# A change to a kernel

A Trainium2 kernel in raw Bass. Each change is traced through the code before it is run; then its result is given, and at the end why.

## The inputs

From the reference program:

~~~python
D_MODEL = 1024
BATCH = 1
SEQ = 256
DEPTH = 2
CHUNK = 64
Q_BLOCK = 128
MEM_LEN = 256
A_HEADS = 8
A_HEAD_DIM = 64
A_LEFT_CHUNKS = 8
A_BAND = (A_LEFT_CHUNKS + 1) * CHUNK
A_REL_MIN = -(CHUNK - 1)
A_REL_MAX = 256
A_REL_SIZE = A_REL_MAX - A_REL_MIN + 1
B_HEADS = 8
B_Q_LORA = 384
B_KV_LORA = 256
B_NOPE = 64
B_ROPE = 32
B_V = 64
ROPE_BASE = 10000.0
C_HEADS = 8
C_HEAD_DIM = 64
N_BRANCHES = 3
BRANCH_WIDTH = 512
A_COLS = 3 * A_HEADS * A_HEAD_DIM
B_COLS = B_Q_LORA + B_KV_LORA + B_ROPE
C_COLS = 3 * C_HEADS * C_HEAD_DIM
GATE_COLS = N_BRANCHES * D_MODEL
IN_COLS = A_COLS + B_COLS + C_COLS + C_HEADS + GATE_COLS
XA_HEADS = 4
XA_HEAD_DIM = 128
FFN_HIDDEN = ((8 * D_MODEL // 3 + 255) // 256) * 256
LN_EPS = 1e-5
RMS_EPS = 1e-6
CTX_LEN = 256
GRID_W = 64
A_WIDTH = 512
A_GROUPS = 4
CHUNK_2 = 128
B_QK_DIM = 64
B_V_DIM = 2 * B_QK_DIM
B_WIDTH = B_HEADS * B_V_DIM
QK_COLS = 2 * B_HEADS * B_QK_DIM
ROPE_THETA = 10000.0
C_WIDTH = 512
CONV_W = 3
N_BRANCH = 3
A_U = 0
def setup_inputs(seed=0):
    out = dict(first_inputs(seed))
    for name, value in second_inputs(seed + 1).items():
        if name != "x":
            out[name + "_2"] = value
    return out
def setup_inputs(seed=0):
    import zlib
    import numpy as np
    out = dict(_drawn_inputs(seed))
    spreads = {}
    factors = {'b_gate': 8.0,
     'b_q_norm': 8.0,
     'b_kv_norm': 8.0,
     'norm1_g_2': 4.497,
     'norm2_g_2': 18.791,
     'sgu_ln_g_2': 49.944,
     'sgu_b_2': 49.648,
     'q_norm_g_2': 29.551,
     'k_norm_g_2': 34.774,
     'lam_q1_2': 3.299,
     'lam_k1_2': 200.0,
     'lam_q2_2': 6.346,
     'lam_k2_2': 200.0,
     'subln_g_2': 200.0,
     'ffn_conv_b_2': 20.447}
    for name, (base, spread) in spreads.items():
        noise = np.random.default_rng([zlib.crc32(name.encode()), seed]).standard_normal(out[name].shape)
        drawn = base * np.exp(spread * noise) if base else spread * noise
        out[name] = __import__('jax').numpy.asarray(drawn.astype(out[name].dtype))
    for name, factor in factors.items():
        out[name] = (out[name] * factor).astype(out[name].dtype)
    return out
~~~

## The kernel

This version passes the check below. Parts that the changes do not touch are left out, as marked.

~~~python
from collections import Counter
from contextlib import ExitStack
import numpy as np
import concourse.bass as bass
from concourse import mybir
F32, F32R, I32, BF16 = mybir.dt.float32, mybir.dt.float32r, mybir.dt.int32, mybir.dt.bfloat16
ALU, ACT, AX = mybir.AluOpType, mybir.ActivationFunctionType, mybir.AxisListType
P, D, T, L = 128, 1024, 256, 2
KD = D // P
CH = 512
SLOTS, RAWS, UNIT = 4, 7, 1024
FFN = 2816
NCH = FFN // 256
LN_EPS, RMS_EPS = 1e-5, 1e-6
ALPHA = (2 * L) ** 0.25
# ... lines 16 to 29 left out
C1 = dict(ident=0, ones=128, chunk=256, causal=640, invf=1024, sign=1025, quarter=1026, turn=1027, pick=1028, both=1028 + 2 * TURN)
NC1 = C1["both"] + NH
C2 = dict(cos=0, sin=128, turn=256)
# ... lines 33 to 39 left out
X_FIRST, LN_ROWS, NORMAL = 32, 32, 40
# ... lines 41 to 59 left out
def ffn_units(chunk, unit, gu, down):
# ... lines 61 to 64 left out
    def down_rows(c):
        unit(down, [(c, 0)], D)
# ... lines 67 to 77 left out
def stream(v):
# ... lines 79 to 101 left out
    def wide(w, kn, k=0):
        for j in range(k, k + kn):
            unit(w, [(j, 0)], D)
# ... lines 105 to 108 left out
    paired = {n: v[n].reshape(L, D, 2, NCH, 256).swapaxes(2, 3).reshape(L, D, 2 * FFN) for n in ("ffn_w_gu", "ffn_up_2")}
    for l in range(L):
# ... lines 111 to 121 left out
        uq = np.concatenate([uq, uq[..., 80:96], uq[..., 64:80]], -1).reshape(QL, D)
# ... lines 123 to 129 left out
        for kind, n, d in LATE + LAST:
            if kind == "gate":
                chunk(w_in, GATE_COL + n * D + d * CH)
# ... lines 133 to 170 left out
    def by_heads(w):
        qk = w[:, QK_COL:V_COL].reshape(D, 2, 2, NH, 64).swapaxes(2, 3)[..., ROTATED].reshape(D, V_COL - QK_COL)
        return np.concatenate([w[:, :QK_COL], qk, w[:, V_COL:]], -1)
    def second(l):
        w_in = by_heads(v["w_in_2"][l])
        branch = (v["w_br_a_2"][l], v["w_br_b_2"][l], v["w_br_c_2"][l])
        def gate(n, d):
            chunk(w_in, GATE2_COL + n * D + d * CH)
# ... lines 179 to 195 left out
    for l in range(L):
# ... lines 197 to 202 left out
class Count:
    def __init__(self):
        self.seen = Counter()
    def next(self, sem, n=1, view=""):
        self.seen[(sem.name, view)] += n
        return self.seen[(sem.name, view)]
    def ahead(self, sem, n=1, view=""):
        return self.seen[(sem.name, view)] + n
    def skip(self, sem, n=1, view=""):
        self.seen[(sem.name, view)] += n
# ... lines 213 to 218 left out
def build(nc, a, split, n_first):
# ... lines 220 to 222 left out
    with ExitStack() as ctx:
# ... lines 224 to 238 left out
        par1_all, par2_all = sb("par1_all", L * NP1), sb("par2_all", L * NP2)
        mods_all, mod = sb("mods_all", L * 48 * 2), [sb(f"mod{i}", 48) for i in range(2)]
# ... lines 241 to 250 left out
        aux = ctx.enter_context(nc.psum_tensor("aux", [P, 4, CH], F32))
# ... lines 252 to 266 left out
        ln_inverse = sem("ln_inverse")
        normal_ready = sem("normal_ready")
        normal_turned = sem("normal_turned")
# ... lines 270 to 370 left out
        def half(h):
            return slice(h * 4 * T, (h + 1) * 4 * T)
# ... lines 373 to 394 left out
        def qk_table(c, sine, tt):
            o = C2["turn"] + 256 * (c // 2) + 128 * sine + 64 * tt
# ... lines 397 to 427 left out
        def quarter(q):
            return slice(q * CH, (q + 1) * CH)
        x_first, ln_rows, normal = zt(X_FIRST, 8), zt(LN_ROWS, 8), zt(NORMAL, 8)
        def token_piece(buf, tt, h):
            return buf[:, tt * D + h * CH:tt * D + (h + 1) * CH]
# ... lines 433 to 443 left out
        def token_scale(tt):
            return small[:, 50 + tt:51 + tt]
        def token_shift(tt):
            return small[:, 52 + tt:53 + tt]
# ... lines 448 to 486 left out
        def _(pe):
# ... lines 488 to 515 left out
            def feature_units(p, kn=KD, kper=2, base=0, src=None, width=CH, tiles=((0, P), (P, P), (2 * P, P), (3 * P, P)), fresh=(),
# ... lines 517 to 519 left out
                for k0 in range(0, kn, kper):
                    wh, wl, low = next_unit(not head or k0)
                    runs = [(k,) for k in range(k0, k0 + kper)] if len(fresh) == KD else [range(k0, k0 + kper)]
                    for i, ks in enumerate(runs):
                        if len(fresh) == KD and ks == (0,):
                            pe.wait_ge(first_hi, t.next(first_hi))
                            for j, (c, w) in enumerate(tiles):
# ... lines 527 to 529 left out
                            for j, (c, w) in enumerate(tiles):
                                low_product(lin[0:w, p, j * T:(j + 1) * T], wl[:, c:c + w], tile(xh, base), False)
                            pe.wait_ge(inputs_ready, t.next(inputs_ready))
                            for j, (c, w) in enumerate(tiles):
                                low_product(lin[0:w, p, j * T:(j + 1) * T], wh[:, c:c + w], tile(xl, base), False)
                            continue
                        for k in ks:
# ... lines 537 to 540 left out
                            for j, (c, w) in enumerate(tiles):
# ... lines 542 to 546 left out
                        for k in ks:
                            for j, (c, w) in enumerate(tiles):
# ... lines 549 to 564 left out
            def token_units(p, src=None, after=(), fresh=(), kn=KD, base=0):
                xh, xl = src or (in_hi, in_lo)
                pe.wait_ge(lin_free[p], t.next(lin_free[p]))
                for k0 in range(0, kn, 2):
                    wh, wl, low = next_unit()
                    runs = [(k,) for k in (k0, k0 + 1)] if len(fresh) == KD else [(k0, k0 + 1)]
                    for i, ks in enumerate(runs):
                        if len(fresh) == KD and ks == (0,):
                            pe.wait_ge(first_hi, t.next(first_hi))
                            halves = [(lin[:, p, tt * CH:(tt + 1) * CH], slice(tt * P, (tt + 1) * P)) for tt in range(2)]
# ... lines 575 to 583 left out
                        for k in ks:
                            if k in fresh:
                                pe.wait_ge(inputs_ready, t.next(inputs_ready))
                            w = slice((k - k0) * CH, (k - k0 + 1) * CH)
                            for tt in range(2):
                                s = slice((base + k) * T + tt * P, (base + k) * T + (tt + 1) * P)
# ... lines 590 to 592 left out
                        for k in ks:
                            w = slice((k - k0) * CH, (k - k0 + 1) * CH)
                            for tt in range(2):
                                s = slice((base + k) * T + tt * P, (base + k) * T + (tt + 1) * P)
# ... lines 597 to 606 left out
                for j in range(KD):
                    high_product(out(j), wh[:, j * P:(j + 1) * P], tile(xh, k), tile(xl, k), k == 0 and j % 2 == 0)
                low_part(low)
                for j in range(KD):
                    mm = low_product(out(j), wl[:, j * P:(j + 1) * P], tile(xh, k), k == kn - 1)
                mm.then_inc(units_used, 1)
            def aux_tile(j):
                return aux[:, j // 2, (j % 2) * T:(j % 2 + 1) * T]
            def tokens(buf, k, tt):
                return buf[:, k * T + tt * P:k * T + (tt + 1) * P]
            def rows_unit(out, k, first, src):
                xh, xl = src
                wh, wl, low = next_unit()
                for tt in range(2):
                    for h in range(2):
                        token_high(out(tt, h), tokens(xh, k, tt), tokens(xl, k, tt), wh[:, h * CH:(h + 1) * CH], first)
                low_part(low)
                for tt in range(2):
                    for h in range(2):
                        mm = token_low(out(tt, h), tokens(xh, k, tt), wl[:, h * CH:(h + 1) * CH], False)
                mm.then_inc(units_used, 1)
            def last_rows(out, k, src):
                xh, xl = src
                units = next_unit(), next_unit()
                for tt in range(2):
                    for h, (wh, wl, low) in enumerate(units):
                        if tt == 0:
                            low_part(low)
                        for i in range(2):
                            w = slice(i * CH, (i + 1) * CH)
                            mm = token_product(out(tt, h), tokens(xh, k + i, tt), tokens(xl, k + i, tt), wh[:, w], wl[:, w], False, i == 1)
                        mm.then_inc(units_used if tt else tiles_done, 1)
            def first_rows(second_half):
                for k in range(KD - 2):
                    if k in (0, KD // 2):
                        pe.wait_ge(inputs_ready, t.next(inputs_ready))
                    rows_unit(rows_bank, k, k == 0, (in_hi, in_lo))
                    if k == 1:
                        second_half()
                last_rows(rows_bank, KD - 2, (in_hi, in_lo))
            def turn(tt, tiles):
                for k in tiles:
                    mm = pe.transpose(normal_tile(k)[:, tt * P:(tt + 1) * P], normal[:, tt * D + k * P:tt * D + (k + 1) * P], ident)
                return mm
            def turn_first():
# ... lines 652 to 660 stand in the diff
                low_part(low)
                for c in range(4):
                    for i in range(2):
                        w = slice(i * CH + c * P, i * CH + (c + 1) * P)
                        mm = product(out(4 * h + c), wh[:, w], wl[:, w], tile(xh, k + i), tile(xl, k + i), False, i == 1)
                    if c == 1:
                        mm.then_inc(tiles_done, 1)
                mm.then_inc(units_used, 1)
            def mixer_out(second_half):
                for k in range(KD - 2):
                    if k in (0, KD // 2):
                        pe.wait_ge(inputs_ready, t.next(inputs_ready))
                    wide_unit(aux_tile, k, KD, (in_hi, in_lo))
                    if k == 1:
                        second_half()
                for h in range(2):
                    last_blocks(aux_tile, KD - 2, h, (in_hi, in_lo))
            def group_squares(tiles, first, last, squared=sq_ready):
                for q in range(first, last):
                    pe.wait_ge(squared, t.next(squared))
                    for k in (2 * q, 2 * q + 1):
                        rows = slice(32 * (k % 4), 32 * (k % 4) + 32)
                        mm = pe.matmul(shares[rows, :], ones[:, 0:32], zt(tiles + k), start=(k < 4), stop=(k >= 4), skip_group_check=True)
                if last == 4:
                    mm.then_inc(shares_done, 1)
            def token_var(b):
                pe.wait_ge(shares_ready, t.next(shares_ready))
                for tt in range(2):
                    mm = pe.matmul(square_sums(b)[:, tt:tt + 1], share_copy[:, tt * P:(tt + 1) * P], share[:, :],
                                   start=(tt == 0), stop=True, skip_group_check=True)
                mm.then_inc(var_ready, 1)
            def spread_inverse(b):
                pe.wait_ge(inverse_ready, t.next(inverse_ready))
                for tt in range(2):
                    mm = pe.transpose(inverse_out(b)[:, tt * P:(tt + 1) * P], token_inverse[:, tt:tt + 1].to_broadcast([P, P]), ident)
                mm.then_inc(inverse_wide, 1)
            def gate_up(p, after=()):
                pe.wait_ge(lin_free[p], t.next(lin_free[p]))
                for k0 in (0, KD // 2):
                    wh, wl, low = next_unit()
                    blocks = [(k, up, slice((2 * (k - k0) + up) * P, (2 * (k - k0) + up + 1) * P)) for k in range(k0, k0 + KD // 2)
                              for up in range(2)]
                    for k, up, w in blocks:
                        pe.matmul(lin[:, p, up * CH:(up + 1) * CH], wh[:, w], in_both[:, :, k * T:(k + 1) * T],
                                  start=(k == 0), stop=(k == KD - 1), skip_group_check=True)
# ... lines 706 to 763 left out
            def pair_scores(p):
# ... lines 765 to 769 left out
                def one(g, tt):
# ... lines 771 to 773 left out
                    else:
                        r = slice(64 * (h % 2), 64 * (h % 2) + 64)
# ... lines 776 to 834 left out
            def first_fill():
                yield from token_units(0)
                yield from feature_units(1)
                yield from feature_units(0, kper=4, width=2 * P, tiles=((0, P), (P, P)))
# ... lines 839 to 844 left out
                for u in range(3):
                    wh, wl, low = next_unit()
                    low_part(low)
                    for s in range(2):
# ... lines 849 to 851 left out
                        for j in range(4):
                            w = slice(s * CH + j * P, s * CH + (j + 1) * P)
# ... lines 854 to 861 left out
                for k in range(2):
                    for tt in range(2):
                        s = slice((LATB + 3 + k) * T + tt * P, (LATB + 3 + k) * T + (tt + 1) * P)
# ... lines 865 to 872 left out
                for k in range(2):
                    for j in range(4):
                        w = slice(k * CH + j * P, k * CH + (j + 1) * P)
# ... lines 876 to 910 left out
            def first_layer(l, fill):
# ... lines 912 to 930 left out
                t.skip(mod_added, HEADS // TURN)
# ... lines 932 to 938 left out
                advance(keys, 2)
                turn_first()
                turn_second(0)
                turn_second(1)
                run(keys)
                values = token_units(1, (br_hi, br_lo))
                advance(values, 2)
                feature_chunk(0, fresh=TILES, after={0: lambda: turn_second(2), 1: lambda: turn_second(3)})
                advance(values, 1)
                memory_scores(0)
                memory_scores(1)
                fill = modulation_units(0)
                advance(fill, 1)
                run(values)
                advance(fill, 1)
                for h in range(4):
                    memory_transposes(h)
                    if h < 2:
                        memory_scores(h + 2)
                    advance(fill, XA_BEFORE_V[h])
                    if h == 0:
                        pe.wait_ge(xv_ready, t.next(xv_ready))
                    memory_values(h)
                    advance(fill, XA_BEFORE_T[h])
                unit_columns(late_columns)
                pe.wait_ge(lin_free[1], t.next(lin_free[1]))
                for k in range(2):
                    pe.wait_ge(y_lo_done, t.next(y_lo_done))
                    rows_unit(memory_bank, k, k == 0, (br_hi, br_lo))
                pe.wait_ge(y_lo_done, t.next(y_lo_done, 2))
                last_rows(memory_bank, 2, (br_hi, br_lo))
                fill = norm_with_modulation()
                last = l == L - 1
                ffn(columns_behind(fill), last, True)
                if last:
                    last_norm()
                else:
                    return norm_with_modulation()
            def columns_behind(fill):
                def between(q):
                    turn_second(q)
                    advance(fill, 1)
                return {0: lambda: between(2), 1: lambda: between(3), 2: unit_columns}
            def norm_with_modulation():
# ... lines 983 to 989 stand in the diff
            def last_norm():
                fill, units = modulation_units(), feature_units(0, fresh=QUARTERS)
                advance(fill, 3)
                advance(units, 1)
                turn_first()
                advance(units, 1)
                for q in range(4):
                    turn_second(q)
                advance(fill, 1)
                advance(units, 1)
                advance(fill, 4)
                advance(units, 1)
                unit_columns()
            def keep_busy(count):
                for _ in range(count):
                    pe.matmul(lin[:, 0, 0:CH].rearrange("p (n t) -> p n t", n=8), zero_w[:, 0:1].to_broadcast([P, P]),
                              zero_w[:, :].unsqueeze(1).to_broadcast([P, 8, 64]), start=True, stop=True, skip_group_check=True)
            def rms():
                def token_sums(k):
                    pe.wait_ge(sq_ready, t.next(sq_ready))
                    for tt in range(2):
                        mm = pe.matmul(square_sums(1)[:, tt:tt + 1], zt(MG + k)[:, tt * P:(tt + 1) * P], ones[:, 0:1],
                                       start=(k == 6 and tt == 0), stop=(k == 7), skip_group_check=True)
                    return mm
                for tiles in PARTS[:-2]:
                    pe.wait_ge(sq_ready, t.next(sq_ready))
                    for k in tiles:
                        rows = slice(32 * (k % 4), 32 * (k % 4) + 32)
                        mm = pe.matmul(shares[rows, :], ones[:, 0:32], zt(MG + k), start=(k < 4), stop=(k >= 2), skip_group_check=True)
                mm.then_inc(shares_done, 1)
                token_sums(6)
                pe.wait_ge(shares_ready, t.next(shares_ready))
                for tt in range(2):
                    pe.matmul(square_sums(1)[:, tt:tt + 1], share_copy[:, tt * P:(tt + 1) * P], share[:, :],
                              start=False, stop=False, skip_group_check=True)
                mm = token_sums(7)
                mm.then_inc(var_ready, 1)
                pe.wait_ge(lin_free[0], t.ahead(lin_free[0]))
                keep_busy(2)
                spread_inverse(0)
                keep_busy(3)
            def qk_transposes(c, free=None):
                pe.wait_ge(qk_turned, t.next(qk_turned))
                if free:
# ... lines 1034 to 1041 left out
                t.skip(qk_done)
# ... lines 1043 to 1062 left out
            def diff_values(n, kts):
# ... lines 1064 to 1073 left out
                if tt == 1:
                    t.skip(yb_taken)
# ... lines 1076 to 1087 left out
            def head_outputs(h):
# ... lines 1089 to 1099 left out
                t.skip(yb_taken)
# ... lines 1101 to 1168 left out
            for l in range(L):
# ... lines 1170 to 1182 left out
            for l in range(L):
                second_layer(4, True, normed_chunk if l else lambda: feature_chunk(0, fresh=TILES), l == 1)
        @block.scalar
        def _(act):
            t = Count()
            n = [0]
            def hi_part():
                i = n[0]
                n[0] += 1
                if i < n_units and split[i]:
                    s = order[i]
                    act.wait_ge(landed[i % RAWS], 16 * (i // RAWS + 1))
                    act.wait_ge(units_used, s + 1)
                    act.activation(whi[s % SLOTS][:, :], raw[i % RAWS][:, :], ACT.Copy).then_inc(hi_ready, 1)
            def hi_parts(count):
                for _ in range(count):
                    hi_part()
            def units_done(more=0):
                act.wait_ge(units_used, order[n[0] + more - SLOTS] + SLOTS)
            def units(count):
                for _ in range(count):
                    hi_part()
                    yield
            def evacuate(p, count, dst, src=None, func=ACT.Copy, scale=1.0, more=0):
                hi_parts(count)
                units_done(more)
                act.activation(dst, lin[:, p, :] if src is None else src, func, scale=scale).then_inc(lin_free[p], 1)
            def input_hi(dst, src):
                act.wait_ge(x_ready, t.next(x_ready))
                act.activation(dst, src, ACT.Copy).then_inc(x_hi, 1)
            def root(dst, src, done, scale, e):
                act.activation(dst, src, ACT.Sqrt, bias=eps[0:dst.shape[0], e:e + 1], scale=scale).then_inc(done, 1)
            def halves_hi(src):
                for h in range(2):
                    input_hi(in_hi[:, half(h)], src[:, half(h)])
            def quarter_hi(q, src):
                input_hi(in_hi[:, quarter(q)], src)
            def row_load(i):
                if i:
                    act.wait_ge(rows_used, i)
                act.dma_start(ln_rows, a["ln_rows"][i:i + 1, :].to_broadcast([P, 2 * D])).then_inc(rows_landed, 16)
            def token_root(tt):
                act.wait_ge(ln_var, t.next(ln_var))
                root(token_std[:, tt:tt + 1], token_moments(tt)[:, 1:2], ln_std, 1.0, 0)
            def normalise(tt, first, last):
                if first == 0:
                    act.wait_ge(ln_inverse, t.next(ln_inverse))
# ... lines 1230 to 1238 stand in the diff
            def norm_root(b, e):
                act.wait_ge(var_ready, t.next(var_ready))
                root(token_std, square_sums(b), std_ready, 1.0, e)
            def latent_square(q):
                act.activation(zt(MG + 2 * q, 2), x[:, quarter(q)], ACT.Square).then_inc(sq_ready, 1)
            def exps(g):
                act.wait_ge(maxed, t.next(maxed))
                for tt, s in enumerate(score(g)):
                    act.activation(s, s, ACT.Exp, bias=stat(g, "minus")[:, tt:tt + 1], scale=-1.0, accum_out=stat(g, "total")[:, tt:tt + 1])
                act.drain().then_inc(exp_done, 1)
            def transposed(n, e=0):
                act.wait_ge(trans_done, t.next(trans_done))
                act.activation(probs_tr(e)[:, 0:n], aux[:, 2 + e, 0:n], ACT.Copy).then_inc(pt_ready, 1)
            def output_hi(tile, count, b=3):
                act.wait_ge(pv_done, t.next(pv_done, count))
                act.activation(br_hi[:, tile * T:(tile + 1) * T], aux[:, b, 0:T], ACT.Copy).then_inc(y_hi, 1)
            def gate_loads(g):
                act.dma_start(gate_row[g % 2][:, :], a["gate_bias"][g:g + 1, :].to_broadcast([P, CH])).then_inc(row_landed[g % 2], 16)
            def gate(g, br, d):
                act.wait_ge(gate_sum, t.next(gate_sum))
                tile = zt(GATES + 8 * br + 4 * d, 4)
                act.activation(tile, tile, ACT.Sigmoid)
                act.drain().then_inc(gate_ready, 1)
                if g + 2 < 6 * L:
                    gate_loads(g + 2)
            def first_fill(l):
                yield from units(3)
                evacuate(0, 1, zt(AV, 4))
                act.drain().then_inc(a_v, 1)
                yield
                yield from units(3)
                evacuate(1, 1, zt(LAT, 4))
                yield
                yield from units(1)
                hi_part()
                units_done()
                act.activation(zt(LAT + 4, 2), lin[:, 0, 0:2 * T], ACT.Copy)
                act.drain()
                act.activation(zt(LSQ, 5), zt(LAT, 5), ACT.Square).then_inc(sq_ready, 1)
                yield
                hi_part()
                act.wait_ge(lat_ready, t.next(lat_ready))
                act.activation(q_st[:, 0:T], lin[:, 0, CH:CH + T], ACT.Sqrt, bias=eps[:, 1:2], scale=D / QL)
                root(q_st[:, T:2 * T], lin[:, 0, CH + T:CH + 2 * T], std_ready, D / KVL, 1)
# ... lines 1283 to 1288 left out
                evacuate(1, 1, zt(CQ, 4), scale=64 ** -0.5)
# ... lines 1290 to 1293 left out
                act.activation(e, e, ACT.Exp, scale=-1.0)
                act.drain()
                act.activation(e, e, ACT.Ln, bias=eps[0:NH, 2:3]).then_inc(f_log, 1)
# ... lines 1297 to 1300 left out
                act.activation(zt(BQ, 4)[0:64], lin[0:64, 0, :], ACT.Copy, scale=96 ** -0.5).then_inc(lin_free[0], 1)
# ... lines 1302 to 1304 left out
                act.activation(zt(BQ + 4, 4)[0:64], lin[0:64, 1, :], ACT.Copy, scale=96 ** -0.5).then_inc(lin_free[1], 1)
# ... lines 1306 to 1344 left out
            def first_layer(l):
                act.dma_start(zt(REL, 12), a["rel"][l * P:(l + 1) * P, :]).then_inc(bias_landed, 16)
                evacuate(0, 4, zt(AQ, 4), scale=64 ** -0.5)
# ... lines 1348 to 1379 left out
                normalise(0, 0, 4)
                token_root(1)
                normalise(1, 0, 4)
                hi_parts(2)
                normal_hi("ln_mix", l, 0)
                normal_hi("ln_mix", l, 1)
                hi_part()
                normal_hi("ln_mix", l, 2)
                normal_hi("ln_mix", l, 3)
# ... lines 1389 to 1391 left out
                normal_hi("ln_mix", l, 4)
                normal_hi("ln_mix", l, 5)
                hi_part()
                normal_hi("ln_mix", l, 6)
                normal_hi("ln_mix", l, 7)
                hi_parts(2)
                evacuate(0, 0, zt(XQ, 4), scale=128 ** -0.5, more=1)
                act.drain().then_inc(staged, 1)
                memory_heads()
                last = l == L - 1
                if last:
                    act.wait_ge(ctx_landed, t.next(ctx_landed, 16))
                for q in range(4):
                    if last:
                        act.activation(zt(MG + 2 * q, 2), context[:, quarter(q)], ACT.Square).then_inc(ctx_sq, 1)
                    hi_part()
                norm_with_modulation(l, "ln_xa")
                ffn(False, last)
                hi_parts(2)
                norm_with_modulation(l, "ln_ffn", not last)
            def memory_exps(h):
                act.wait_ge(maxed, t.next(maxed))
                for tt in range(2):
                    s = aux[:, h % 2, tt * T:(tt + 1) * T]
                    act.activation(s, s, ACT.Exp, bias=stat(h, "minus")[:, tt:tt + 1], accum_out=stat(h, "total")[:, tt:tt + 1])
                act.drain().then_inc(exp_done, 1)
            def memory_heads():
                act.preload_act_table(ACT.Exp)
                hi_parts(3)
                memory_exps(0)
                memory_exps(1)
                evacuate(1, 0, zt(XV, 4), more=1)
                act.drain().then_inc(xv_ready, 1)
                transposed(CH)
                memory_exps(2)
                output_hi(0, 1)
                transposed(CH)
                memory_exps(3)
                output_hi(1, 1)
                transposed(CH)
                hi_parts(6)
                output_hi(2, 1)
                transposed(CH)
                act.wait_ge(mod_used, n[0] - 1 - order[n[0] - 1])
                act.activation(ytok[:, 2 * P:3 * P], lin[:, 0, 0:P], ACT.Copy).then_inc(mod_row, 1)
                hi_part()
                output_hi(3, 1)
                hi_part()
            def norm_with_modulation(l, name, split=True):
                act.preload_act_table(ACT.Sqrt)
                hi_parts(3)
                token_root(0)
# ... lines 1444 to 1453 stand in the diff
                    normalise(1, 3, 4)
                    row_load(3 * l + ("ln_xa", "ln_ffn").index(name) + 1)
                    normal_hi(name, l, 4)
                    normal_hi(name, l, 5)
                    hi_parts(2)
                    normal_hi(name, l, 6)
                    normal_hi(name, l, 7)
                else:
                    normalise(1, 0, 4)
                    hi_parts(5)
                act.wait_ge(mod_used, n[0] - order[n[0]])
                act.activation(ytok[:, 2 * P:3 * P], lin[:, 1, 0:P], ACT.Copy).then_inc(mod_row, 1)
            def ffn(conv, context_norm=False):
                def first_tiles(units):
                    hi_parts(units)
                    if conv:
                        act.wait_ge(conv_out, t.next(conv_out))
                        src = zt(GB, 2)
                    else:
                        units_done()
                        src = lin[:, 0, 0:CH]
                    base = GB if conv else 0
                    act.activation(zt(base + 8, 2), src, ACT.Silu).then_inc(glu_ready, 1)
                    act.wait_ge(hid_f32, t.next(hid_f32))
                    act.activation(br_hi[:, 0:2 * T], zt(base + 12, 2), ACT.Copy).then_inc(hid_hi, 1)
                def hidden(c, units, behind=0):
                    p = (c + 1) % 2
                    hi_parts(units)
                    if conv:
                        act.wait_ge(conv_out, t.next(conv_out))
                    else:
                        act.wait_ge(halves_added, t.next(halves_added))
                    gate = lin[:, p, 0:T] if conv else summed(conv, c)[:, 0:T]
                    act.activation(silu_tile(conv, c), gate, ACT.Silu).then_inc(glu_ready, 1)
                    hi_parts(behind)
                    act.wait_ge(hid_f32, t.next(hid_f32))
                    act.activation(hidden_tile(br_hi, c), gated_tile(p), ACT.Copy).then_inc(hid_hi, 1)
                if context_norm:
                    hi_parts(4)
                    norm_root(0, 1)
                first_tiles(0 if context_norm else 4)
                early = 2 if conv else 0
                for c in range(2, HIDDEN - 1):
                    hidden(c, 3 if c > FIRST_DOWN else 2)
# ... lines 1498 to 1505 left out
            def modulated_hi(l, shift, k):
                act.wait_ge(x_ready, t.next(x_ready))
                act.activation(in_hi[:, k * T:(k + 1) * T], scaled_tile(k), ACT.Identity, bias=mod[l][:, shift + k:shift + k + 1]).then_inc(x_hi if k else first_hi, 1)
            def rms(l, x, shift, then=None):
                for tiles in PARTS:
                    act.wait_ge(resid2, t.next(resid2, len(tiles)))
                    s = slice(tiles[0] * T, (tiles[-1] + 1) * T)
                    act.activation(zt(MG + tiles[0], len(tiles)), x[:, s], ACT.Square).then_inc(sq_ready, 1)
# ... lines 1514 to 1534 left out
            def qk_out(c, rotate, side=None):
                act.wait_ge(qk_trans, t.next(qk_trans))
                dst = three(zt(Q2 + 4 * c, 4), 4) if c < 2 else key_tiles(c - 2, (0 if rotate else 1) if side is None else side)
                act.activation(dst, three(wide_aux(1 - c % 2), 4), ACT.Copy,
                               scale=1.0 if rotate else qk_gain[:, c // 2:c // 2 + 1]).then_inc(qk_done, 1)
            def diff_exps(n, kts):
                act.wait_ge(maxed, t.next(maxed))
                for m in range(2):
                    s = aux[:, m, 0:kts * P]
                    act.activation(s, s, ACT.Exp, bias=stat(n, "minus")[:, m:m + 1], accum_out=stat(n, "total")[:, m:m + 1])
                act.drain().then_inc(exp_done, 1)
            def head_exps(h):
                act.wait_ge(maxed, t.next(maxed))
                for tt in range(2):
                    for m in range(2):
                        s = aux[:, m, tt * T:(tt + 1) * T]
                        i = slice(2 * tt + m, 2 * tt + m + 1)
                        act.activation(s, s, ACT.Exp, bias=stat(h, "minus", 4)[:, i], accum_out=stat(h, "total", 4)[:, i])
# ... lines 1553 to 1577 left out
            def second_layer(l, x, kts, rotate, normed=None):
# ... lines 1579 to 1634 left out
                act.activation(head_root, small[:, 160:176], ACT.Sqrt, scale=2.0 ** -16).then_inc(yb_std, 1)
                hi_parts(3)
                gates_out(1, zt(GB, 4))
                for h in range(2):
                    act.wait_ge(yb_trans, t.next(yb_trans))
                    act.activation(br_hi[:, (4 + 4 * h) * T:(8 + 4 * h) * T], wide_aux(h), ACT.Copy,
                                   scale=small[:, 20:21]).then_inc(yb_hi, 1)
# ... lines 1642 to 1674 left out
            for l in range(L):
# ... lines 1676 to 1709 left out
        def _(dve):
# ... lines 1711 to 1741 left out
            def split_halves(src, scale=None, shift=None):
                for h in range(2):
                    if scale:
                        scale(h)
# ... lines 1746 to 1752 left out
            def quarters_done(first):
                dve.wait_ge(tiles_done, t.next(tiles_done))
                yield first
                chunk_done(1)
                yield first + 1
            def residual(src, free=None):
                for tt in range(2):
                    for h in range(2):
                        if tt:
                            chunk_done(1)
                        else:
                            dve.wait_ge(tiles_done, t.next(tiles_done))
                        xs = token_piece(x, tt, h)
                        i = dve.scalar_tensor_tensor(xs, xs, ALPHA, src(tt, h), ALU.mult, ALU.add)
                        if free and h:
                            i.then_inc(free[1 - tt], 1)
                        elif tt and h:
                            i.then_inc(resid_ready, 1)
                        settle()
                        if free and tt and h:
                            settle().then_inc(resid_ready, 1)
                        dve.bn_stats(piece_stats(tt, h), xs)
                        if tt and h == 0:
                            token_inverses(0)
                    settle()
                    dve.bn_aggr(token_moments(tt), small[:, 64 + 12 * tt:76 + 12 * tt])
                    settle().then_inc(ln_var, 1)
                token_inverses(1)
            def token_inverses(tt):
                dve.wait_ge(ln_std, t.next(ln_std))
                dve.reciprocal(token_scale(tt), token_std[:, tt:tt + 1])
                settle()
                dve.scalar_tensor_tensor(token_shift(tt), token_moments(tt)[:, 0:1], -1.0, token_scale(tt), ALU.mult, ALU.mult)
                settle().then_inc(ln_inverse, 1)
            def inverse_std():
                dve.wait_ge(std_ready, t.next(std_ready))
                dve.reciprocal(token_inverse, token_std).then_inc(inverse_ready, 1)
            def quarter_lo(q, src):
                input_lo(in_lo[:, quarter(q)], src, in_hi[:, quarter(q)])
            def split_tiles(name, l):
                for k in range(KD):
                    o, tile = slice(k * T, (k + 1) * T), normal_tile(k)
                    done = x_hi if k else first_hi
                    dve.wait_ge(done, t.next(done))
                    dve.tensor_scalar(tile, tile, par1(name + "_g", l, k), par1(name + "_b", l, k), ALU.mult, ALU.add)
                    settle()
                    tt_(in_lo[:, o], tile, in_hi[:, o].bitcast(F32), ALU.subtract).then_inc(inputs_ready, 1)
            def feature_tiles(name, l):
                t.skip(normal_turned, 4 * (3 * L - 1))
                dve.wait_ge(normal_turned, t.next(normal_turned, 4))
                for k in range(KD):
                    dve.tensor_scalar(x[:, k * T:(k + 1) * T], normal_tile(k), par1(name + "_g", l, k), par1(name + "_b", l, k),
                                      ALU.mult, ALU.add)
                settle()
            def token_rows():
                gain, shift = ln_rows[:, 0:D], ln_rows[:, D:2 * D]
                dve.wait_ge(rows_landed, t.next(rows_landed, 16))
                for tt in range(2):
                    s = slice(tt * D, (tt + 1) * D)
                    tt_(x[:, s], normal[:, s], gain, ALU.mult)
                    settle()
                    yield
                    i = tt_(x[:, s], x[:, s], shift, ALU.add)
                    if tt:
                        i.then_inc(rows_used, 1)
                    settle()
                    yield
            def modulation_bias(l, tile, src, count):
                dve.wait_ge(mod_trans, t.next(mod_trans))
                rows = l * 96 + 2 * tile
                return tt_(mods_all[:, rows:rows + 2 * count].rearrange("p (t s) -> p t s", s=2), src.rearrange("p (t s) -> p t s", s=2),
                           par2("ada_b", l, tile, count).unsqueeze(2).to_broadcast([P, count, 2]), ALU.add)
            def unit_bias(l, c):
                modulation_bias(l, 4 * c, lin[:, 1, CH:CH + 16], 8).then_inc(lin_free[1], 1)
            def bias_tile(g):
                mix, h = divmod(g, NH)
                b = (zt(REL, 12)[:, h * SW:(h + 1) * SW], c1[:, C1["chunk"]:C1["chunk"] + SW], zt(FT, 12)[:, h * SW:(h + 1) * SW])[mix]
                return b[:, 0:P], b[:, P:SW]
            def lowest(g):
                if g == 0:
                    dve.wait_ge(bias_landed, t.next(bias_landed, 16))
                lo_part()
                dve.wait_ge(scores_done, t.next(scores_done))
                for tt, (s, b) in enumerate(zip(score(g), bias_tile(g))):
                    dve.tensor_tensor_reduce(out=s, in0=s, in1=b, scale=-1.0, scalar=HUGE, op0=ALU.add, op1=ALU.min,
                                             accum_out=stat(g, "minus")[:, tt:tt + 1])
                rows, new = mod_rows(g), aux[:, g % 2, SW:CH]
                i = copy(rows, new) if g % TURN == 0 else tt_(rows, rows, new, ALU.add)
                if (g + 1) % TURN == 0:
                    i.then_inc(mod_row, 1)
                settle().then_inc(maxed, 1)
            def divide(g):
                dve.wait_ge(exp_done, t.next(exp_done))
                dve.reciprocal(stat(g, "ratio"), stat(g, "total"))
                settle()
                for tt in range(2):
                    i = dve.tensor_scalar(prob(g)[tt], score(g)[tt], stat(g, "ratio")[:, tt:tt + 1], None, ALU.mult)
                i.then_inc(probs_ready, 1)
            def output_lo(tile, b=3):
                dve.wait_ge(y_hi, t.next(y_hi))
                s = slice(tile * T, (tile + 1) * T)
# ... lines 1854 to 1865 left out
            def latent_lo():
                dve.wait_ge(x_hi, t.next(x_hi))
                s = slice(LATB * T, (LATB + 5) * T)
# ... lines 1869 to 1979 left out
            def first_layer(l):
# ... lines 1981 to 2032 left out
                last = l == L - 1
# ... lines 2034 to 2054 left out
            def memory_heads(l):
# ... lines 2056 to 2059 left out
                def divide(h):
# ... lines 2061 to 2063 left out
                    for tt in range(2):
                        s = slice(tt * T, (tt + 1) * T)
# ... lines 2066 to 2089 left out
            def ffn(l, conv, context_norm=False, rows=None):
                def taps(c):
                    return [par2("ffn_conv", l, 16 * (c // 2) + 4 * (c % 2) + up, 4) for up in (0, 8)]
                def convolved(u, o, w):
# ... lines 2094 to 2099 left out
                    for i in range(len(u)):
                        last = dve.scalar_tensor_tensor(o[i][:, 0:T - 1], u[i][:, 1:T], w[i][:, 2:3], o[i][:, 0:T - 1],
# ... lines 2102 to 2171 left out
            def rms_modulate(l, x, i, shift):
                inverse_std()
                dve.wait_ge(inverse_wide, t.next(inverse_wide))
                for k in range(KD + 1):
# ... lines 2176 to 2180 left out
                    if k:
                        o = slice((k - 1) * T, k * T)
# ... lines 2183 to 2212 left out
            def qk_chunk(c, rotate, then=None):
                p = c % 2
                z, y = lin[:, p, :], qk_turn(c)
                scale = qk_scale(c).unsqueeze(2)
# ... lines 2217 to 2234 left out
                if rotate:
                    for s in range(2):
                        i = tt_(ys[:, :, s], zs[:, :, 1 - s], scale.to_broadcast([P, 16, 32]), ALU.mult)
                    i.then_inc(lin_free[p], 1)
                else:
                    tt_(y.rearrange("p (n d) -> p n d", d=64), z.rearrange("p (n d) -> p n d", d=64), scale.to_broadcast([P, 16, 64]),
# ... lines 2241 to 2256 left out
            def second_fill(l):
# ... lines 2258 to 2274 left out
                for i in range(4):
# ... lines 2276 to 2278 left out
                    if i == 0:
                        dve.wait_ge(x_hi, t.next(x_hi))
                        s = slice(12 * T, 16 * T)
# ... lines 2282 to 2367 left out
            def second_layer(l, x, kts, rotate, coming=None, done=resid2):
# ... lines 2369 to 2428 left out
                for tt in range(2):
                    n = slice(8 * tt, 8 * tt + 8)
# ... lines 2431 to 2433 left out
                for h in range(2):
                    o = slice((4 + 4 * h) * T, (8 + 4 * h) * T)
# ... lines 2436 to 2472 left out
            rows = slice(64, 128)
            whole, turns = aux[rows, 0, 0:T], aux[rows, 1, 0:T]
            ang, r = probs[rows, T:2 * T], probs[rows, 0:T]
            column = {name: c1[rows, C1[name]:C1[name] + 1] for name in ("invf", "sign", "quarter", "turn")}
# ... lines 2477 to 2494 left out
            dve.tensor_scalar(rope_turned, r, column["turn"], 3.1415925, ALU.add, ALU.min)
# ... lines 2496 to 2501 left out
            for l in range(L):
                first_layer(l)
            t.skip(pv_done, L * (HEADS + 4))
# ... lines 2505 to 2520 left out
def tiles(v):
    return v.reshape(v.shape[:-1] + (-1, P)).swapaxes(-1, -2)
def shape_constants():
    c1 = np.zeros((P, NC1), np.float32)
    c1[:, 0:P] = np.eye(P)
    c1[:, P:2 * P] = 1.0 / D
# ... lines 2527 to 2535 left out
    c1[64:128, C1["turn"]] = np.repeat([0.25 * 6.283185307179586, 0.0], 2 * half)
# ... lines 2537 to 2548 left out
    for l in range(L):
# ... lines 2550 to 2552 left out
def relative_tiles(rel):
# ... lines 2554 to 2556 left out
    return m.transpose(0, 2, 1, 3).reshape(L * P, NH * SW)
def kernel(**inputs):
# ... lines 2559 to 2564 left out
    one = [tiles(v[n]) for n in ("ln_mix_g", "ln_mix_b", "ln_xa_g", "ln_xa_b", "ln_ffn_g", "ln_ffn_b")]
    forget = np.pad(v["b_forget"], ((0, 0), (0, P - NH)))[:, :, None]
    par1 = np.concatenate(one + [tiles(v["b_q_norm"]), tiles(v["b_kv_norm"]), forget], -1)
    conv = tiles(v["conv_w_2"]).transpose(0, 2, 1, 3).reshape(L, P, 12)
    taps = np.concatenate([v["ffn_conv_w_2"], v["ffn_conv_b_2"][:, None]], 1)
    taps = taps.reshape(L, 4, 2, NCH, 2, P).transpose(0, 5, 3, 2, 4, 1).reshape(L, P, 16 * NCH)
    gains = [v[n][:, ROTATED] for n in ("q_norm_g_2", "k_norm_g_2")]
    twice = [np.concatenate([g, g], -1)[:, :, None] for g in gains]
    par2 = np.concatenate([tiles(v["norm1_g_2"]), tiles(v["norm2_g_2"]), tiles(v["sgu_ln_g_2"])] + twice
                          + [tiles(v["subln_g_2"]), conv, taps, tiles(v["ada_b_2"])], -1)
    weights, n_first, split = stream(v)
    data = dict(
        x_t=feature_major(v["x"]), x_tok=v["x"].reshape(2, P, D).transpose(1, 0, 2).reshape(P, 2 * D),
        ln_rows=np.stack([np.concatenate([v[n + "_g"], v[n + "_b"]], -1) for n in ("ln_mix", "ln_xa", "ln_ffn")], 1).reshape(3 * L, 2 * D), ctx_t=feature_major(v["ctx_2"]), mem_t=feature_major(v["mem"]),
        positions=v["positions"], const1=c1, const2=c2, wstream=weights,
        par1=par1.transpose(1, 0, 2).reshape(P, L * NP1), par2=par2.transpose(1, 0, 2).reshape(P, L * NP2),
        c_pair=np.stack([tiles(v["c_2"][0]), tiles(v["c_ctx_2"])], -1).reshape(P, 2 * KD),
        rel=relative_tiles(v["a_rel_bias"]), gate_bias=v["b_gate"].reshape(6 * L, CH),
        sgu_w=v["sgu_w_2"].transpose(0, 3, 1, 2).reshape(L * P, CH), sgu_b=v["sgu_b_2"].reshape(L, CH),
# ... lines 2584 to 2594 left out
    return out.reshape(P, KD, T).transpose(2, 1, 0).reshape(1, T, D)
~~~

## The check

Each version is built for the chip and then run in the instruction-level simulator with its race detector on. The run must end, and the outputs must be finite and agree with the reference within bounds. A version can fail by a data race, a semaphore race, a deadlock, NaN or inf, wrong values, a read of memory that it has not written, or a refusal by the build. The simulator fills memory that was never written with NaN and refuses most reads of bytes that still belong to an earlier tile. The race detector takes semaphore waits and drains, with what follows from them, as order. Queue order serves between TensorE's matmuls and transposes, except in the row-tile case below; on another engine it does not order a compute instruction's write after an earlier compute instruction's read, whatever the distance. It also counts as data races, when nothing orders them, two engines on one PSUM bank and 32-partition quadrant, reads included; two matmuls from different row tiles of one tiling mode into one bank and quadrant; and two Pool instructions in which different Q7 cores both read or both write the same 16 partitions, the cores being counted from each operand's start partition. A wait on an engine's compute instruction covers its earlier compute instructions. Most reads of SBUF or PSUM bytes last written under another tensor's name are refused, padding included.

## Change 1, to the kernel above

~~~diff
--- before.py
+++ after.py
@@ -652,9 +652,10 @@
                 pe.wait_ge(resid_ready, t.next(resid_ready))
                 pe.wait_ge(normal_ready, t.next(normal_ready, 4))
                 turn(0, TILES)
-            def turn_second(q):
-                pe.wait_ge(normal_ready, t.next(normal_ready))
-                turn(1, (2 * q, 2 * q + 1)).then_inc(normal_turned, 1)
+            def turn_second(q, one_by_one=False):
+                for tiles in ((2 * q,), (2 * q + 1,)) if one_by_one else ((2 * q, 2 * q + 1),):
+                    pe.wait_ge(normal_ready, t.next(normal_ready))
+                    turn(1, tiles).then_inc(normal_turned, 1)
             def last_blocks(out, k, h, src):
                 xh, xl = src
                 wh, wl, low = next_unit()
@@ -983,7 +984,7 @@
                 fill = modulation_units()
                 advance(fill, 5)
                 turn_first()
-                turn_second(0)
+                turn_second(0, True)
                 advance(fill, 1)
                 turn_second(1)
                 return fill
@@ -1230,9 +1231,9 @@
                 for q in range(first, last):
                     c = slice(tt * D + q * T, tt * D + (q + 1) * T)
                     act.activation(normal[:, c], x[:, c], ACT.Identity, bias=token_shift(tt), scale=token_scale(tt)).then_inc(normal_ready, 1)
-            def normal_hi(name, l, k):
+            def normal_hi(name, l, k, alone=False):
                 g, b = l * NP1 + P1[name + "_g"] + k, l * NP1 + P1[name + "_b"] + k
-                if k % 2 == 0:
+                if alone or k % 2 == 0:
                     act.wait_ge(normal_turned, t.next(normal_turned))
                 act.activation(in_hi[:, k * T:(k + 1) * T], normal_tile(k), ACT.Identity, bias=par1_all[:, b:b + 1],
                                scale=par1_all[:, g:g + 1]).then_inc(x_hi if k else first_hi, 1)
@@ -1444,10 +1445,13 @@
                 normalise(0, 0, 4)
                 token_root(1)
                 if split:
-                    normalise(1, 0, 2)
-                    normal_hi(name, l, 0)
-                    normal_hi(name, l, 1)
-                    normalise(1, 2, 3)
+                    act.wait_ge(ln_inverse, t.next(ln_inverse))
+                    for k in range(2):
+                        c = slice(D + k * P, D + (k + 1) * P)
+                        act.activation(normal[:, c], x[:, c], ACT.Identity, bias=token_shift(1), scale=token_scale(1)).then_inc(normal_ready, 1)
+                    normal_hi(name, l, 0, True)
+                    normal_hi(name, l, 1, True)
+                    normalise(1, 1, 3)
                     hi_parts(3)
                     normal_hi(name, l, 2)
                     normal_hi(name, l, 3)
~~~

### Trace

1. The hunks in order.
 - `turn_second(q, one_by_one=False)`: when true, two passes replace one. Each pass waits one `normal_ready`, makes one transpose of the tt=1 half into `normal_tile(k)`, and increments `normal_turned` by one.
 - PE `norm_with_modulation`: calls `turn_second(0, True)`.
 - `normal_hi(..., alone=False)`: when `alone`, an odd k also waits on `normal_turned`.
 - ACT `norm_with_modulation`, split branch: `normalise(1, 0, 2)` becomes an `ln_inverse` wait plus two 128-column activations. Tiles 0 and 1 then use `alone`, followed by `normalise(1, 1, 3)`.

2. Columns written. The old q=0 covered `normal` columns 1024..1279. The new pieces cover k=0: 1024..1151 and k=1: 1152..1279. `normalise(1, 1, 3)` covers q=1 (1280..1535) and q=2 (1536..1791), and `normalise(1, 3, 4)` covers 1792..2047. All 1024 columns of tt=1 are written. The `ln_inverse` wait is made explicitly once, and `normalise` with first=1 does not repeat it. `turn(1, (0,))` reads 1024..1151, which is exactly the first piece. Coverage closes.

3. Count of `normal_ready` in a split norm. ACT gives 4 (tt=0) + 2 + 2 + 1 = 9. PE takes 4 in `turn_first`, 2 in `turn_second(0, True)`, and 1 each for q=1, 2, 3, also 9. The calls for q=2 and q=3 sit in `columns_behind` or beside `feature_chunk`. In the unsplit last norm ACT gives 4+4=8, and `last_norm` takes 4+4=8. This closes.

4. Could ACT and PE deadlock in the new order? ACT issues both pieces before it waits for `normal_turned`. PE can therefore turn tiles 0 and 1 without anything further from ACT. ACT then wakes for tile 0, then tile 1, and then gives q=1 and q=2. PE's `turn_second(1)` needs q=1, which ACT gives after `normal_hi` 1. No cycle arises from these lines.

5. ACT waits on `normal_turned` in a split norm: k=0, k=1, k=2, k=4, k=6, five in all. PE gives 2+1+1+1=5. An ln_mix norm still has four of each. ACT and PE agree.

6. Does any other engine count `normal_turned`? DVE does: `t.skip(normal_turned, 4 * (3 * L - 1))` and then `dve.wait_ge(normal_turned, t.next(normal_turned, 4))`. With L=2 that is 20, then a wait for 24. The new counts are:
 - l=0: ln_mix 4, ln_xa 9, ln_ffn 14.
 - l=1: ln_mix 18, ln_xa 23.
 - The last norm runs from 24 to 27.
 The old last norm ran from 21 to 24, so a wait for 24 meant all four `turn_second` calls were finished. Now 24 is reached after `turn_second(0)` of `last_norm`.

7. What does DVE touch once past that wait? `dve.tensor_scalar(x[:, k * T:(k + 1) * T], normal_tile(k), ...)` runs for k=0..7.
 - For k=2..7 it reads PSUM tiles whose tt=1 halves PE still has to write in `turn_second(1)` to `turn_second(3)`.
 - For k=4..7 it writes `x` columns 1024..2047. ACT reads these in `normalise(1, 0, 4)`, as c = 1024+256q.
 The value 24 certifies only the first quarter of that pass (columns 1024..1279). ACT's reads of 1280..2047 are not ordered with the DVE writes by this wait. The call site of `feature_tiles` is left out, so some other DVE wait before it could still order them. The wait itself no longer does.

8. Is there an earlier clash from the finer split? After the first pass PE has done `turn(1, (0,)).then_inc(normal_turned, 1)` and goes on to tile 1 once `normal_ready` has its second increment. ACT, in `normal_hi(name, l, 0, True)`, wakes on that first `normal_turned` and reads `normal_tile(0)`. Nothing orders PE's transpose of tile 1 against this read, because ACT has already given both `normal_ready` increments. Do tiles 0 and 1 share a bank?

9. The definition of `normal_tile` is left out, so its placement is tested from the geometry. A tile is T=256 fp32 = 1 KiB, and eight tiles fill at least four 2 KiB banks. `aux` has four banks. `lin` holds two chunks of 4*256 fp32, the other four banks, and is in use by `modulation_units` and `feature_chunk` during these norms. The eight tiles therefore fit the four `aux` banks, two per bank.

10. Which two tiles share? In the passing kernel ACT read tiles 0 and 1 after one `normal_turned`, while PE could already turn 2 and 3, since `normalise(1, 0, 2)` had given both increments. DVE's `split_tiles` also rewrites earlier tiles while PE turns later pairs, with no wait from DVE back to PE. Each pair thus needs banks apart from the other pairs. With four banks and four pairs, each pair has exactly one bank, so tiles 0 and 1 share one. This agrees with `aux_tile(j)`, `aux[:, j // 2, ...]`.

11. The consequence: the ACT read of `normal_tile(0)` (128 partitions, all quadrants) and the PE transpose into `normal_tile(1)` are unordered on one bank. The Trainium skill's PSUM page says two engines on one bank and quadrant collide even at disjoint columns, and that the hardware does not arbitrate. The different bytes do not save it. DVE's `tensor_scalar(tile, tile, ...)` on tile 0 waits only for `first_hi`, which follows the same first increment, so it too is unordered with the tile 1 transpose.

12. Could the tile 1 transpose be ordered before the ACT read? `normal_hi(…, 0, True)` waits only for the first of the two increments, and the second is taken after tile 0's read. PE waits on nothing ACT signals after that read. No order exists in either direction.

13. Operand legality. The 128-column activations use the same dtypes and the same [P,1] bias and scale as before. The PE transposes keep their shapes. Nothing here invites a refusal.

14. Weighing. The bank conflict between PE's tile 1 transpose and the ACT read of tile 0 is met first, in the ln_xa norm of layer 0, and no wait orders it. The stale DVE threshold of 24 against 27 would follow in the last norm, as another data race or wrong values. Semaphore totals between PE and ACT agree, so a hang is not expected. The forecast is a data race on a PSUM bank.

Verdict before the run: it fails with a data race (chance of passing: 3 in 100).

### Result

The version failed with a data race.

~~~text
PsumBankConflict: PSUM bank conflict (core 0): DVE READ(aux) and the earlier PE WRITE(aux) both use PSUM bank 4, partitions 0-31, and nothing orders them: the earlier instruction is PE instruction #6448 and engine DVE is only synchronized with PE instructions through #6445.
Prior Instruction I-11125 :  PE Matmult wait:S[normal_ready]>=50 out=[dt.float32@aux_set+384:[[2048, 128], [1, 128]]] in=[dt.float32@c1_set:[[1060, 128], [1, 128]], dt.float32@Z_set+11776:[[18432, 128], [1, 128]]] start_tensor_calc=True stop_tensor_calc=True is_transpose=True tile_size=(128, 128) tile_position=(0, 0) 
Current Instruction I-27539 : DVE TensorScalarPtr wait:S[normal_turned]>=24 out=[dt.float32@x_set:[[2048, 128], [1, 256]]] in=[dt.float32@aux_set:[[2048, 128], [1, 256]], dt.float32@par1_all_set+86:[[108, 128], [1, 1]], dt.float32@par1_all_set+94:[[108, 128], [1, 1]]] op0=AluOpType.mult reverse0=False op1=AluOpType.add reverse1=False apply_transpose=False is_tensor_scalar_addr=False is_scalar_tensor_tensor=False is_tensor_tensor_scan=False negate_second_output=False 
~~~

## Trying a fix

Steps 6 and 7 found this: DVE's `normal_turned` 24 covers PE only through #6445, the last norm's tile 1. PE #6448 (`normal_ready` 50, Z+11776) turns tile 4 into bank 4. The skip must count three split norms' extra increments: 23, then wait for 27.

~~~diff
--- before.py
+++ after.py
@@ -1803,5 +1803,5 @@
                     tt_(in_lo[:, o], tile, in_hi[:, o].bitcast(F32), ALU.subtract).then_inc(inputs_ready, 1)
             def feature_tiles(name, l):
-                t.skip(normal_turned, 4 * (3 * L - 1))
+                t.skip(normal_turned, 4 * (3 * L - 1) + 2 * L - 1)
                 dve.wait_ge(normal_turned, t.next(normal_turned, 4))
                 for k in range(KD):
~~~

Before the last norm PE gives 4 + 5 + 5 + 4 + 5 = 23 increments, and `last_norm` gives four more. DVE now waits for 27, which follows every transpose and thus every ACT normalisation they read. The remaining risk is a left-out line that also counts `normal_turned`, or a later conflict the stop hid. The bank clash of steps 8 to 11 was not what stopped the run, and the split norms come earlier, so a pass is likely. Chance of passing: 92 in 100.

The patched version passed the check.

The run confirms that the wait for 27 closes the conflict and that no later fault shows; the patched version was not run on a chip. The patch cures the fault: DVE again starts after the last norm's final turn, as before the change, and the one-by-one turns stay. "The skip must count" is too strong: leaving the skip and using `t.next(normal_turned, 7)` would also give 27.

## Why change 1 failed

The deciding rule: where no other wait gives the order, a `wait_ge` on a cumulative count has to name at least the total reached at the increment it relies on, here the last norm's final one. Before the change 20 + 4 was exactly that increment. The Trainium skill's PSUM page gives the bank rule. A chip would be harmed, since the released DVE can collide with PE and read halves not yet transposed.

The trace in hindsight. Steps 6 and 7 hold the real cause, but the trace put a wrong one first.

- Step 10, "so tiles 0 and 1 share one", is false. The message has DVE read tile 0 at aux+0 and PE write tile 4's second half at aux+384. Tiles 0 and 4 therefore fill one bank, and tile 1 lies in another. The premise "Each pair thus needs banks apart from the other pairs" is false for the same reason.
- Step 10's "no wait from DVE back to PE" is false too: `feature_units` waits on `inputs_ready`, which `split_tiles` increments.
- Step 11's collision and step 14's "is met first, in the ln_xa norm of layer 0" fall with it. The patched version keeps the one-by-one turns and passes.

Step 10 guessed at the left-out `normal_tile`. Step 7's doubt about another protecting wait is settled: none covered the pair.

To carry over. When a change adds or removes increments of a semaphore, recompute every cumulative threshold on every engine that waits on it, hard-coded skips included. Do not infer which tiles share a PSUM bank from a helper whose definition is not printed.
